# Sample-phase state additions contracted over all 128 partitions, with cleared key rows and a moved `ux`

A Trainium2 kernel in raw Bass, reviewed for correctness before it was run.

## The reference

~~~python
import math
import jax, jax.numpy as jnp
from jax import lax
import numpy as np
D_MODEL = 1024
BATCH = 1
SEQ = 512
DEPTH = 2
DEC_BATCH = 8
DEC_SEQ = 4
PAST_LEN = 4096
PAGE_SIZE = 128
ML_HEADS = 4
ML_DK = 64
ML_DV = 64
ML_W = ML_HEADS * ML_DV
GD_HEADS = 4
GD_DK = 128
GD_DV = 128
GD_KW = GD_HEADS * GD_DK
GD_VW = GD_HEADS * GD_DV
GD_CONV = 4
GD_CONV_CH = 2 * GD_KW + GD_VW
HG_HEADS = 4
HG_DK = 64
HG_DV = 64
HG_W = HG_HEADS * HG_DV
MIX_W = ML_W + GD_VW + HG_W
D_FF = -(-8 * D_MODEL // (3 * 256)) * 256
CHUNK = 64
EPS = 1e-6
NEG = -1e30
IN_SIZES = (ML_HEADS * ML_DK, ML_HEADS * ML_DK, ML_W, ML_W, ML_HEADS, ML_HEADS,
            GD_KW, GD_KW, GD_VW, GD_VW, GD_HEADS, GD_HEADS,
            HG_HEADS * HG_DK, HG_HEADS * HG_DK, HG_W, HG_W)
IN_WIDTH = sum(IN_SIZES)
kernel_name = 'hymba_style_mlstm_gdn_hgrn2_step'
def _split_points():
    pts, acc = [], 0
    for s in IN_SIZES[:-1]:
        acc += s
        pts.append(acc)
    return pts
def _rmsnorm(x, w):
    xf = x.astype(jnp.float32)
    return xf * lax.rsqrt(jnp.mean(xf * xf, axis=-1, keepdims=True) + EPS) * w.astype(jnp.float32)
def _head_norm(o, w):
    return o * lax.rsqrt(jnp.mean(o * o, axis=-1, keepdims=True) + EPS) * w.astype(jnp.float32)
def _l2norm(x):
    return x * lax.rsqrt(jnp.sum(x * x, axis=-1, keepdims=True) + EPS)
def _heads(a, h):
    b, t, _ = a.shape
    return jnp.transpose(a.reshape(b, t, h, -1), (0, 2, 1, 3))
def _merge(a):
    b, h, t, d = a.shape
    return jnp.transpose(a, (0, 2, 1, 3)).reshape(b, t, h * d)
def _chunk_len(t):
    return CHUNK if t % CHUNK == 0 else t
def _to_chunks(a, L):
    b, h, t = a.shape[:3]
    return jnp.moveaxis(a.reshape((b, h, t // L, L) + a.shape[3:]), 2, 0)
def _from_chunks(a):
    a = jnp.moveaxis(a, 0, 2)
    b, h, nc, L, d = a.shape
    return a.reshape(b, h, nc * L, d)
def _masked_exp(mask, logw):
    return jnp.where(mask, jnp.exp(jnp.where(mask, logw, 0.0)), 0.0)
def _mlstm_scan(q, k, v, logi, logf, C0, n0, m0):
    L = _chunk_len(q.shape[2])
    causal = jnp.tril(jnp.ones((L, L), bool))
    def step(carry, inp):
        C, n, m = carry
        qc, kc, vc, li, lf = inp
        b = jnp.cumsum(lf, axis=-1)
        inter = b + m[..., None]
        draw = b[..., :, None] - b[..., None, :] + li[..., None, :]
        mt = jnp.maximum(inter, jnp.max(jnp.where(causal, draw, NEG), axis=-1))
        w_inter = jnp.exp(inter - mt)
        qk = jnp.einsum('bhtd,bhsd->bhts', qc, kc) * _masked_exp(causal, draw - mt[..., None])
        num = w_inter[..., None] * jnp.einsum('bhtd,bhde->bhte', qc, C) + jnp.einsum('bhts,bhse->bhte', qk, vc)
        den = w_inter * jnp.einsum('bhtd,bhd->bht', qc, n) + jnp.sum(qk, axis=-1)
        h = num / jnp.maximum(jnp.abs(den), jnp.exp(-mt))[..., None]
        m_new = mt[..., -1]
        bl = b[..., -1]
        w_c = jnp.exp(bl + m - m_new)
        ks = kc * jnp.exp(bl[..., None] - b + li - m_new[..., None])[..., None]
        C_new = w_c[..., None, None] * C + jnp.einsum('bhsd,bhse->bhde', ks, vc)
        n_new = w_c[..., None] * n + jnp.sum(ks, axis=2)
        return (C_new, n_new, m_new), h
    xs = tuple(_to_chunks(a, L) for a in (q, k, v, logi, logf))
    (C, n, m), h = lax.scan(step, (C0, n0, m0), xs)
    return _from_chunks(h), C, n, m
def _gdn_scan(q, k, v, g, beta, S0):
    L = _chunk_len(q.shape[2])
    incl = jnp.tril(jnp.ones((L, L), bool))
    strict = jnp.tril(jnp.ones((L, L), bool), -1)
    eye = jnp.eye(L, dtype=jnp.float32)
    def step(S, inp):
        qc, kc, vc, gc, bc = inp
        d = jnp.cumsum(gc, axis=-1)
        gam = _masked_exp(incl, d[..., :, None] - d[..., None, :])
        a = jnp.where(strict, bc[..., :, None] * jnp.einsum('bhtd,bhsd->bhts', kc, kc) * gam, 0.0)
        rhs = jnp.concatenate([vc * bc[..., None], kc * (bc * jnp.exp(d))[..., None]], axis=-1)
        sol = lax.linalg.triangular_solve(a + eye, rhs, left_side=True, lower=True)
        w_v, w_k = sol[..., :GD_DV], sol[..., GD_DV:]
        u = w_v - jnp.einsum('bhld,bhde->bhle', w_k, S)
        attn = jnp.einsum('bhtd,bhsd->bhts', qc, kc) * gam
        o = jnp.einsum('bhtd,bhde->bhte', qc * jnp.exp(d)[..., None], S) + jnp.einsum('bhts,bhse->bhte', attn, u)
        dl = d[..., -1]
        S_new = jnp.exp(dl)[..., None, None] * S + jnp.einsum(
            'bhsd,bhse->bhde', kc * jnp.exp(dl[..., None] - d)[..., None], u)
        return S_new, o
    xs = tuple(_to_chunks(a, L) for a in (q, k, v, g, beta))
    S, o = lax.scan(step, S0, xs)
    return _from_chunks(o), S
def _hgrn_scan(q, logf, k, i, S0):
    L = _chunk_len(q.shape[2])
    incl = jnp.tril(jnp.ones((L, L), bool))[:, :, None]
    def step(S, inp):
        qc, lfc, kc, ic = inp
        bc = jnp.cumsum(lfc, axis=2)
        dec = _masked_exp(incl, bc[:, :, :, None, :] - bc[:, :, None, :, :])
        attn = jnp.einsum('bhtc,bhsc,bhtsc->bhts', qc, kc, dec)
        o = jnp.einsum('bhtc,bhce->bhte', qc * jnp.exp(bc), S) + jnp.einsum('bhts,bhse->bhte', attn, ic)
        bl = bc[:, :, -1]
        S_new = jnp.exp(bl)[..., None] * S + jnp.einsum('bhsc,bhse->bhce', kc * jnp.exp(bl[:, :, None] - bc), ic)
        return S_new, o
    xs = tuple(_to_chunks(a, L) for a in (q, logf, k, i))
    S, o = lax.scan(step, S0, xs)
    return _from_chunks(o), S
def _block(x, C0, n0, m0, S_gd0, buf0, S_hg0, lb, norm1_w, w_in, ml_i_bias, ml_f_bias, ml_norm_w,
           gd_conv_w, gd_A_log, gd_dt_bias, gd_norm_w, hg_norm_w, w_out, norm2_w, w_gate_up, w_down):
    f32 = jnp.float32
    dt = x.dtype
    T = x.shape[1]
    h = _rmsnorm(x, norm1_w).astype(dt)
    proj = jnp.einsum('btd,de->bte', h, w_in).astype(f32)
    (ml_q, ml_k, ml_v, ml_o, ml_i, ml_f,
     gd_q, gd_k, gd_v, gd_g, gd_a, gd_b,
     hg_q, hg_f, hg_i, hg_g) = jnp.split(proj, _split_points(), axis=-1)
    q = _heads(ml_q, ML_HEADS)
    k = _heads(ml_k, ML_HEADS) * (ML_DK ** -0.5)
    v = _heads(ml_v, ML_HEADS)
    logi = jnp.swapaxes(ml_i + ml_i_bias.astype(f32), 1, 2)
    logf = jnp.swapaxes(jax.nn.log_sigmoid(ml_f + ml_f_bias.astype(f32)), 1, 2)
    h_ml, C, n, m = _mlstm_scan(q, k, v, logi, logf, C0.astype(f32), n0.astype(f32), m0.astype(f32))
    h_ml = jax.nn.sigmoid(_heads(ml_o, ML_HEADS)) * h_ml
    y_ml = _merge(_head_norm(h_ml, ml_norm_w))
    conv_in = jnp.concatenate([gd_q, gd_k, gd_v], axis=-1)
    full = jnp.concatenate([buf0.astype(f32), conv_in], axis=1)
    cw = gd_conv_w.astype(f32)
    conv = jax.nn.silu(sum(full[:, j:j + T] * cw[j] for j in range(GD_CONV)))
    new_buf = full[:, T:]
    cq, ck, cv = jnp.split(conv, [GD_KW, 2 * GD_KW], axis=-1)
    q = _l2norm(_heads(cq, GD_HEADS)) * (GD_DK ** -0.5)
    k = _l2norm(_heads(ck, GD_HEADS))
    v = _heads(cv, GD_HEADS)
    g = -jnp.exp(gd_A_log.astype(f32)) * jax.nn.softplus(gd_a + gd_dt_bias.astype(f32))
    beta = jax.nn.sigmoid(gd_b)
    o_gd, S_gd = _gdn_scan(q, k, v, jnp.swapaxes(g, 1, 2), jnp.swapaxes(beta, 1, 2), S_gd0.astype(f32))
    y_gd = _merge(_head_norm(o_gd, gd_norm_w) * jax.nn.silu(_heads(gd_g, GD_HEADS)))
    lbh = lb.reshape(HG_HEADS, 1, HG_DK)
    z = _heads(hg_f, HG_HEADS)
    sz = jax.nn.sigmoid(z)
    logf_hg = jnp.log(lbh + (1.0 - lbh) * sz)
    k_hg = (1.0 - lbh) * (1.0 - sz)
    q_hg = jax.nn.silu(_heads(hg_q, HG_HEADS))
    i_hg = _heads(hg_i, HG_HEADS)
    o_hg, S_hg = _hgrn_scan(q_hg, logf_hg, k_hg, i_hg, S_hg0.astype(f32))
    y_hg = _merge(_head_norm(o_hg, hg_norm_w) * jax.nn.silu(_heads(hg_g, HG_HEADS)))
    mix = jnp.concatenate([y_ml, y_gd, y_hg], axis=-1).astype(dt)
    x = x + jnp.einsum('bte,ed->btd', mix, w_out)
    h2 = _rmsnorm(x, norm2_w).astype(dt)
    gate, up = jnp.split(jnp.einsum('btd,df->btf', h2, w_gate_up), 2, axis=-1)
    x = x + jnp.einsum('btf,fd->btd', jax.nn.silu(gate) * up, w_down)
    return x, C, n, m, S_gd, new_buf, S_hg
def _trunk(x, states, lb, weights, final_norm_w):
    C, n, m, S_gd, buf, S_hg = states
    (norm1_w, w_in, ml_i_bias, ml_f_bias, ml_norm_w, gd_conv_w, gd_A_log, gd_dt_bias, gd_norm_w,
     hg_norm_w, w_out, norm2_w, w_gate_up, w_down) = weights
    outs = []
    for l in range(DEPTH):
        x, *new = _block(x, C[l], n[l], m[l], S_gd[l], buf[l], S_hg[l], lb[l], norm1_w[l], w_in[l],
                         ml_i_bias[l], ml_f_bias[l], ml_norm_w[l], gd_conv_w[l], gd_A_log[l], gd_dt_bias[l],
                         gd_norm_w[l], hg_norm_w[l], w_out[l], norm2_w[l], w_gate_up[l], w_down[l])
        outs.append(new)
    y = _rmsnorm(x, final_norm_w).astype(x.dtype)
    st = [jnp.stack([o[i] for o in outs]).astype(x.dtype) for i in range(6)]
    return (y, *st)
def setup_inputs(seed: int = 0) -> dict:
    key = jax.random.key(seed)
    ks = jax.random.split(key, 24)
    f32 = jnp.float32
    def nrm(k, shape, scale):
        return jax.random.normal(k, shape, f32) * scale
    dt = jnp.exp(jax.random.uniform(ks[14], (DEPTH, GD_HEADS), f32, math.log(1e-3), math.log(0.1)))
    return {
        'x_prompt': nrm(ks[0], (BATCH, SEQ, D_MODEL), 1.0),
        'x_sample': nrm(ks[1], (DEC_BATCH, DEC_SEQ, D_MODEL), 1.0),
        'state_mlstm_C': nrm(ks[2], (DEPTH, DEC_BATCH, ML_HEADS, ML_DK, ML_DV), 0.1),
        'state_mlstm_n': jnp.abs(nrm(ks[3], (DEPTH, DEC_BATCH, ML_HEADS, ML_DK), 0.1)),
        'state_mlstm_m': nrm(ks[4], (DEPTH, DEC_BATCH, ML_HEADS), 0.5),
        'state_gdn_S': nrm(ks[5], (DEPTH, DEC_BATCH, GD_HEADS, GD_DK, GD_DV), 0.1),
        'state_gdn_conv': nrm(ks[6], (DEPTH, DEC_BATCH, GD_CONV - 1, GD_CONV_CH), 1.0),
        'state_hgrn_S': nrm(ks[7], (DEPTH, DEC_BATCH, HG_HEADS, HG_DK, HG_DV), 0.3),
        'norm1_w': 1.0 + nrm(ks[8], (DEPTH, D_MODEL), 0.02),
        'w_in': nrm(ks[9], (DEPTH, D_MODEL, IN_WIDTH), D_MODEL ** -0.5),
        'ml_i_bias': nrm(ks[10], (DEPTH, ML_HEADS), 0.1),
        'ml_f_bias': 3.0 + 3.0 * jax.random.uniform(ks[11], (DEPTH, ML_HEADS), f32),
        'ml_norm_w': 1.0 + nrm(ks[12], (DEPTH, ML_DV), 0.02),
        'gd_conv_w': nrm(ks[13], (DEPTH, GD_CONV, GD_CONV_CH), GD_CONV ** -0.5),
        'gd_A_log': jnp.log(jax.random.uniform(ks[15], (DEPTH, GD_HEADS), f32, 1.0, 16.0)),
        'gd_dt_bias': dt + jnp.log(-jnp.expm1(-dt)),
        'gd_norm_w': 1.0 + nrm(ks[16], (DEPTH, GD_DV), 0.02),
        'hg_lower_bounds': nrm(ks[17], (DEPTH, HG_HEADS * HG_DK), 0.1),
        'hg_norm_w': 1.0 + nrm(ks[18], (DEPTH, HG_DV), 0.02),
        'w_out': nrm(ks[19], (DEPTH, MIX_W, D_MODEL), MIX_W ** -0.5),
        'norm2_w': 1.0 + nrm(ks[20], (DEPTH, D_MODEL), 0.02),
        'w_gate_up': nrm(ks[21], (DEPTH, D_MODEL, 2 * D_FF), D_MODEL ** -0.5),
        'w_down': nrm(ks[22], (DEPTH, D_FF, D_MODEL), D_FF ** -0.5),
        'final_norm_w': 1.0 + nrm(ks[23], (D_MODEL,), 0.02),
    }
def reference(x_prompt, x_sample, state_mlstm_C, state_mlstm_n, state_mlstm_m, state_gdn_S, state_gdn_conv,
              state_hgrn_S, norm1_w, w_in, ml_i_bias, ml_f_bias, ml_norm_w, gd_conv_w, gd_A_log, gd_dt_bias,
              gd_norm_w, hg_lower_bounds, hg_norm_w, w_out, norm2_w, w_gate_up, w_down, final_norm_w):
    f32 = jnp.float32
    probs = jax.nn.softmax(hg_lower_bounds.astype(f32), axis=0)
    lb = jnp.cumsum(probs, axis=0) - probs[0]
    weights = (norm1_w, w_in, ml_i_bias, ml_f_bias, ml_norm_w, gd_conv_w, gd_A_log, gd_dt_bias, gd_norm_w,
               hg_norm_w, w_out, norm2_w, w_gate_up, w_down)
    B = x_prompt.shape[0]
    zero_states = (jnp.zeros((DEPTH, B, ML_HEADS, ML_DK, ML_DV), f32),
                   jnp.zeros((DEPTH, B, ML_HEADS, ML_DK), f32),
                   jnp.zeros((DEPTH, B, ML_HEADS), f32),
                   jnp.zeros((DEPTH, B, GD_HEADS, GD_DK, GD_DV), f32),
                   jnp.zeros((DEPTH, B, GD_CONV - 1, GD_CONV_CH), f32),
                   jnp.zeros((DEPTH, B, HG_HEADS, HG_DK, HG_DV), f32))
    y_prompt, p_C, p_n, p_m, p_S, p_conv, p_H = _trunk(x_prompt, zero_states, lb, weights, final_norm_w)
    sample_states = (state_mlstm_C, state_mlstm_n, state_mlstm_m, state_gdn_S, state_gdn_conv, state_hgrn_S)
    y_sample, s_C, s_n, s_m, s_S, s_conv, s_H = _trunk(x_sample, sample_states, lb, weights, final_norm_w)
    return (y_prompt, y_sample, p_C, p_n, p_m, p_S, p_conv, p_H, s_C, s_n, s_m, s_S, s_conv, s_H)
_drawn_inputs = setup_inputs
def setup_inputs(seed=0):
    import zlib
    import numpy as np
    out = dict(_drawn_inputs(seed))
    spreads = {}
    factors = {'ml_norm_w': 13.414,
     'gd_norm_w': 12.957,
     'hg_norm_w': 7.52,
     'norm2_w': 2.942,
     'final_norm_w': 8.462}
    for name, (base, spread) in spreads.items():
        noise = np.random.default_rng([zlib.crc32(name.encode()), seed]).standard_normal(out[name].shape)
        drawn = base * np.exp(spread * noise) if base else spread * noise
        out[name] = __import__('jax').numpy.asarray(drawn.astype(out[name].dtype))
    for name, factor in factors.items():
        out[name] = (out[name] * factor).astype(out[name].dtype)
    return out
~~~

## The kernel before

This version passed the check below.

Parts that the change does not touch are left out, as marked.

~~~python
from contextlib import ExitStack, contextmanager
import numpy as np
import concourse.bass as bass
from concourse import mybir
F32 = mybir.dt.float32
F32R = mybir.dt.float32r
U32 = mybir.dt.uint32
ALU = mybir.AluOpType
ACT = mybir.ActivationFunctionType
AX = mybir.AxisListType
P = 128
D, SEQ, DEPTH, NSEQ, DSEQ = 1024, 512, 2, 8, 4
SAMP = NSEQ * DSEQ
TOK = SEQ + SAMP
HALF = TOK // 2
NT = SEQ // P + 1
H = 4
DKM, DKG, DKH = 64, 128, 64
CONV = 4
GT = 3 * H * DKG // P
KT = D // P
FF = 2816
FT = FF // P
MIX = H * (DKM + DKG + DKH)
EPS = 1e-6
LEVELS = 7
TINY = 2.0 ** -63
NEVER = -1e4
ML_QK, ML_VO, GD_QKV, GD_G, HG_QF, HG_IG = 0, 512, 1032, 2568, 3088, 3600
GROUP = 520
# ... lines 31 to 33 left out
LI, LF, GG, BETA = 0, 4, 8, 12
ARENA = 21240
SLOTS = 11
SEM0 = 110
EXP_LN = "natural_log_exp_and_others"
# ... lines 39 to 64 left out
class Signals:
    def __init__(self, nc):
        self.nc, self.named = nc, {}
    def __getitem__(self, name):
        if name not in self.named:
            self.named[name] = self.nc.alloc_semaphore(name, num=SEM0 + len(self.named))
        return self.named[name]
@contextmanager
def phase(nc):
# ... lines 74 to 76 left out
    for s in sig.named.values():
        nc.release_semaphore(s)
# ... lines 79 to 83 left out
class Memory:
    def __init__(self, nc, stack, const_at, n_const):
# ... lines 86 to 88 left out
        self.all = stack.enter_context(nc.sbuf_tensor("sbuf", [P, self.arena], F32))
        self.area, self.tensors = None, 0
        self.top = 0
        self.bank = [stack.enter_context(nc.psum_tensor(f"bank{i}", [P, 512], F32)) for i in range(8)]
# ... lines 93 to 127 left out
    def tensor(self, shape, dtype):
        self.tensors += 1
        with self.nc.sbuf_tensor(f"arena{self.tensors}", [P] + list(shape), dtype) as t:
# ... lines 131 to 265 left out
HALF_OF = (slice(0, HALF), slice(HALF, TOK))
# ... lines 267 to 326 left out
def input_phase(nc, m, d, l):
# ... lines 328 to 342 left out
    OLD = NSEQ * (CONV - 1)
    NF = 5
    FLAT = ((1, GD_G, 520), (0, ML_VO, 520), (2, HG_IG, 512))
    widths = [512] * NF + [w for _, _, w in FLAT]
    PER = 5
    parts = ExitStack()
    FIRST = 4 * NF
# ... lines 350 to 698 left out
def sample_states(m):
    m.top = m.gdF_at
    st = {"S_gd": m.take(H, NSEQ, DKG), "C_ml": m.take(2, NSEQ, DKM + 1), "S_hg": m.take(2, NSEQ, DKH),
          "m_ml": m.take(NSEQ, H).rearrange("p b h -> p h b")}
    st["n_rows"] = m.take(P)
    assert m.top <= m.gdC_at
    return st
def load_states(sp, m, d, l, st, sig):
# ... lines 707 to 720 left out
STORES = 16 * (4 * H + 1)
# ... lines 722 to 737 left out
HALVES = tuple((odd, slice(64 * odd, 64 * odd + 64)) for odd in range(2))
def chunk_phase(nc, m, st, nseq, c, d=None, l=None, prompt=None):
    sample = c is None
    L = DSEQ if sample else P
    T = nseq * L
    nl = 2 if sample else LEVELS
    W = H * T
    tile = NT - 1 if sample else None
    upto = m.c("upto_s" if sample else "upto", T)[:, 0:T]
    same = m.c("same_s" if sample else "ones", T)[:, 0:T]
    endsel = m.c("end_s", T)
    ident = m.c("ident", T)[:, 0:T]
    ones = m.c("ones")
    rows = layer_rows(m)
    def low(lv):
        return m.c(f"low{lv}", T)[:, 0:T]
    def up(lv):
        return m.c(f"up{lv}", T)[:, 0:T]
    def heads(ap, n=None):
        return ap.rearrange("p (h n) -> p h n", h=H)
    def over_heads(mask):
        return bc(mask.unsqueeze(1), mask.shape[0], H, mask.shape[1])
    def per_head(col, n):
        return bc(col.unsqueeze(2), col.shape[0], H, n)
    m.top = m.arena
    padded = m.take(6, H, T)
    mq, mqw, hq, hqe = (padded[:, i] for i in range(4))
    lq = [padded[:, 4], padded[:, 5]]
    t4 = lambda: m.take(H, T)
    tv = lambda: m.take(H, DKG)
    kn, qn, EA, EB, X, Y, kd, qd, edb = (t4() for _ in range(9))
    A = EA
    at = m.top
    AM = [t4(), t4()]
    first = m.top
    m.take(5, H * DKG)
    spot = lambda i, n: m.view(first + i * H * DKG, H, n)
    sqk, r = spot(0, T), spot(0, DKG)
    sqq, u = spot(1, T), spot(1, DKG)
    p1 = spot(2, T)
    ug, og = spot(3, T), m.view(first + 3 * H * DKG, H * DKG)
    Dg, kdec = spot(4, T), spot(4, DKG)
    vS = m.take(H, 2, T)
    oS = m.take(H * DKG)
    gates = m.take(16)
    dcol, ddc, kfac, msg, nbeta = m.take(12), m.take(4), m.take(4), m.take(4), m.take(4)
    hk, bH, hlf, hkd, mk = (m.take(2, T) for _ in range(5))
    hkdT, mks = (m.take(2 * P), m.take(2 * P)) if sample else \
        (a.rearrange("p x t -> p (x t)") for a in (hkd, mk))
    lev = m.take(nl, 2, T)
    lk = [m.take(2, T) for _ in range(2)]
    hacc, htmp = t4(), [t4(), t4()]
    hms, hog = m.take(4), m.take(H * DKH)
    vext = m.take(H, DKM + 1)
    ua, ma, M, mW = t4(), t4(), t4(), t4()
    wexp = t4()
    bcol, acol, gend, emt, den, mms, kw = (m.take(12 if i == 0 else 4) for i in range(7))
    mog = m.take(H * DKM)
    m_sq = m.take(H * DKM) if sample else hlf.rearrange("p x t -> p (x t)")
    lbm, lbn = m.take(2), m.take(2)
    mix = m.take(MIX) if sample else m.view(at, MIX)
    if sample:
        kqx = m.take(H, nseq, 2, T)
        hqx, mqx = m.take(2, nseq, 2, T), m.take(2, nseq, 2, T)
        mnum, hnum = m.take(H, DKM + 1), m.take(H, DKH)
        ux = m.take(nseq, H * DKG)
        end_w = m.take(2, nseq)
        hx = m.view(m.tokp_at + 2 * nseq * DKG, H, nseq, DKH)
        vx = m.view(m.tokp_at + 2 * nseq * DKG + H * nseq * DKH, H, nseq, DKM + 1)
        seqcol = m.c("seq_of_column").rearrange("p (b t) -> p b t", b=nseq)
        seqrow = m.c("seq_of_row", T)
    M0, M1, H0, H1, G0, G1, G2, G3 = m.bank
    if sample:
        gt = lambda a, z: m.gdC[:, a:z, :]
        mlF, hgF = (lambda a, z: m.mlF[:, a:z, SEQ:]), (lambda a, z: m.hgF[:, a:z, SEQ:])
        tk = lambda g, a, z: m.tokp[0:T, tile, g, a:z]
        gates_src = m.gates[0:T, tile, :]
        hTc = m.hT[:, :, SEQ:]
    else:
        gt = lambda a, z: m.gdF[:, a:z, bass.ds(c * P + (CONV - 1), P)]
        mlF = lambda a, z: m.mlF[:, a:z, bass.ds(c * P, P)]
        hgF = lambda a, z: m.hgF[:, a:z, bass.ds(c * P, P)]
        tk = lambda g, a, z: m.tokp[:, bass.ds(c, 1), g, a:z].rearrange("p o n -> p (o n)")
        gates_src = m.gates[:, bass.ds(c, 1), :].rearrange("p o n -> p (o n)")
# ... lines 822 to 828 left out
    def seqs(ap):
        return ap.rearrange("p x (b j) -> p x b j", b=nseq)
    mcol = m.mcol_s if sample else m.mcol
    with phase(nc) as (sig, block):
# ... lines 833 to 839 left out
        def _(act):
# ... lines 841 to 849 left out
            def norm(i):
                b, sq = ((G0, sqk), (G1, sqq))[i]
                act.wait_ge(sig["norm_sums"], i + 1)
                act.activation(flat(sq), b[:, 0:W], ACT.Ln, bias=EPS).then_inc(sig["norm_ln"], 1)
# ... lines 854 to 878 left out
            act.wait_ge(sig["ml_arows"], 1)
            act.copy(flat(ma), M0[:, 0:W]).then_inc(sig["ml_a_taken"], 1)
            act.wait_ge(sig["gd_X0"], 1)
            act.copy(flat(X[0:T]), G2[0:T, 0:W]).then_inc(sig["X_ready"], 1)
# ... lines 883 to 885 left out
            def inverse(lv):
# ... lines 887 to 889 left out
                act.wait_ge(sig["inv_p1"], lv)
                act.copy(flat(p1[0:T]), G0[0:T, 0:W]).then_inc(sig["inv_p1_taken"], 1)
            def hg_decays():
                act.wait_ge(sig["lev"], 2 * nl)
# ... lines 894 to 898 left out
            def decayed_keys():
                act.wait_ge(sig["k_turned"], 1)
                act.wait_ge(sig["gd_kfac"], 1)
                for h in range(H):
                    act.activation(kdec[0:T, h], G3[0:T, h * DKG:(h + 1) * DKG], ACT.Copy, scale=kfac[0:T, h:h + 1]
                                   ).then_inc(sig["gd_kdec"], 1)
            def ml_weights():
# ... lines 906 to 915 left out
            if sample:
# ... lines 917 to 920 left out
                act.wait_ge(sig["gd_x"], 1)
                for b in range(nseq):
                    act.activation(hx[0:T, :, b], heads(tk(2, I2, I2 + H * DKH)), ACT.Copy, scale=seqrow[:, b:b + 1])
                    act.activation(vx[0:T, :, b], vext[0:T], ACT.Copy, scale=seqrow[:, b:b + 1]
                                   ).then_inc(sig["values_spread"], 1)
            for lv in range(3, nl):
                inverse(lv)
            act.wait_ge(sig["ml_kwD"], 1)
            act.activation(kw[0:T], kw[0:T], ACT.Exp).then_inc(sig["ml_kw"], 1)
            act.wait_ge(sig["ml_mt"], 1)
            act.activation(emt[0:T], mcol[0:T, :], ACT.Exp, scale=-1.0).then_inc(sig["ml_emt"], 1)
            act.wait_ge(sig["gd_kS"], 1)
            act.copy(oS[0:T], G3[T:2 * T, :]).then_inc(sig["oS_taken"], 1)
            def both_heads(out, bank, n, ready, done):
                act.wait_ge(sig[ready], 1)
                for odd in range(2):
                    act.copy(out[0:T, odd::2], bank[odd * T:(odd + 1) * T, 0:2 * n].rearrange("p (j n) -> p j n", j=2)
                             ).then_inc(sig[done], 1)
            def spread(seqs_of):
                for b in seqs_of:
                    act.activation(ux[0:T, b], flat(u[0:T]), ACT.Copy, scale=seqrow[:, b:b + 1]
                                   ).then_inc(sig["u_spread"], 1)
            both_heads(mnum, M1, DKM + 1, "ml_num", "ml_num_taken")
            act.wait_ge(sig["gd_u"], 1)
            act.copy(flat(u[0:T]), G1[0:T, :]).then_inc(sig["u_ready"], 1)
            act.wait_ge(sig["hg_k_turned"], 1)
            act.copy(hkdT[0:T, :], H1[0:T, 0:2 * P]).then_inc(sig["hg_kT"], 1)
            act.wait_ge(sig["u_ready"], 1)
            spread(range(4))
            act.wait_ge(sig["ml_h"], H)
            head_squares(heads(m_sq[0:T, :]), heads(mog[0:T, :]), mms[0:T], "ml")
            rstd(mms[0:T], DKM, "ml_ms", "ml_rstd")
            spread(range(4, nseq))
            both_heads(hnum, H0, DKH, "hg_o", "hg_o_taken")
            act.wait_ge(sig["gd_o"], 1)
            head_squares(heads(og[0:T, :]), heads(G2[0:T, :]), msg[0:T], "gd")
            rstd(msg[0:T], DKG, "gd_ms", "gd_rstd")
            act.wait_ge(sig["hg_o_taken"], 2)
            head_squares(heads(hog[0:T, :]), hnum[0:T], hms[0:T], "hg")
            rstd(hms[0:T], DKH, "hg_ms", "hg_rstd")
            act.wait_ge(sig["mix_turned"], 1)
            act.copy(hTc[:, 2:6, :], M1[:, 0:W].rearrange("p (k t) -> p k t", k=4))
        @block.gpsimd
        def _(pool):
            def mul(out, a, b):
                return pool.tensor_tensor(out, a, b, ALU.mult)
            def blocks(lv):
                pool.wait_ge(sig["gd_A"], H)
                if lv > 2:
                    pool.wait_ge(sig["inv_p1"], lv - 2)
                mul(AM[lv % 2][0:T], A[0:T], over_heads(low(lv))).then_inc(sig["AM_ready"], 1)
            if sample:
                pool.memset(padded, 0.0).then_inc(sig["padding"], 1)
                pool.memset(vS[:, :, 1], 0.0).then_inc(sig["v_padding"], 1)
                pool.wait_ge(sig["padding"], 1)
            pool.wait_ge(sig["gates_taken"], 1)
            mul(ug[0:T], over_heads(upto), per_head(gg, T)).then_inc(sig["gd_ug"], 1)
            pool.wait_ge(sig["ml_acol"], 1)
            mul(ua[0:T], over_heads(ident), per_head(acol[0:T], T)).then_inc(sig["ml_ua_ready"], 1)
            pool.wait_ge(sig["gd_EB"], 1)
            mul(EB[0:T], EB[0:T], over_heads(upto)).then_inc(sig["gd_EBm"], 1)
            blocks(1)
            if nl > 2:
                blocks(2)
            pool.tensor_copy(vext[0:T, :, 0:DKM], heads(tk(0, V0, V0 + H * DKM))).then_inc(sig["ml_v"], 1)
            pool.memset(vext[0:T, :, DKM:], 1.0).then_inc(sig["ml_v"], 1)
            if sample:
                pool.wait_ge(sig["ml_v"], 2)
            pool.wait_ge(sig["gd_edb"], 1)
            pool.wait_ge(sig["gd_kn"], 1)
            mul(kd, kn, edb).then_inc(sig["gd_kd"], 1)
            if sample:
                pool.wait_ge(sig["gd_qn"], 1)
            mul(qd, qn, edb).then_inc(sig["gd_qd"], 1)
            if sample:
                pool.wait_ge(sig["gd_kd"], 1)
                pool.wait_ge(sig["gd_qd"], 1)
                for h in range(H):
                    mul(kqx[:, h, :, 0], bc(kd[:, h].unsqueeze(1), P, nseq, T), seqcol)
                    x = mul(kqx[:, h, :, 1], bc(qd[:, h].unsqueeze(1), P, nseq, T), seqcol)
                x.then_inc(sig["gd_x"], 1)
                pool.wait_ge(sig["gd_x"], 1)
            def ml_mask():
                pool.wait_ge(sig["ml_E"], 1)
                mul(mW[0:T], mW[0:T], over_heads(upto)).then_inc(sig["ml_W"], 1)
            for s in range(1, nl + 1):
                if 2 < s + 2 < nl:
                    blocks(s + 2)
                pool.wait_ge(sig["hg_masked"], s + 1)
                if s > 1:
                    pool.wait_ge(sig["hg_sum"], s - 1)
                pool.tensor_tensor(hacc[0:T], hacc[0:T], htmp[s % 2][0:T], ALU.add).then_inc(sig["hg_sum"], 1)
                if s == 2:
                    ml_mask()
            if sample:
                pool.wait_ge(sig["ml_W"], 1)
                pool.wait_ge(sig["hg_qe"], 2)
                pool.wait_ge(sig["ml_qw"], 2)
                for ready, out, src in (("mqx_ready", mqx, mqw), ("hqx_ready", hqx, hqe)):
                    for h in range(H):
                        x = mul(out[:, h // 2, :, h % 2], bc(src[:, h].unsqueeze(1), P, nseq, T), seqcol)
                    x.then_inc(sig[ready], 1)
        @block.vector
        def _(dve):
# ... lines 1025 to 1037 left out
            dve.wait_ge(sig["ml_bcols"], 1)
            dve.tensor_copy(bcol[0:T, 0:4], M1[0:T, 0:4]).then_inc(sig["ml_b"], 1)
            dve.tensor_copy(bcol[:, 8:12], M1[:, 8:12]).then_inc(sig["ml_b"], 1)
            dve.wait_ge(sig["ml_b"], 2)
            tt(acol[0:T], li, bcol[0:T, 0:4], ALU.subtract).then_inc(sig["ml_acol"], 1)
            dve.tensor_scalar(nbeta[0:T], beta, -1.0, None, ALU.mult).then_inc(sig["nbeta"], 1)
            dve.wait_ge(sig["gd_dcols"], 1)
            dve.tensor_copy(dcol[0:T, 0:8], G3[0:T, 0:8]).then_inc(sig["dcol_taken"], 1)
            for j in range(2):
                z = hgF(2 + j, 3 + j).rearrange("p a t -> p (a t)")
                dve.tensor_scalar(hk[:, j], z, lbn[:, j:j + 1], lbm[:, j:j + 1], ALU.mult, ALU.add
                                  ).then_inc(sig["hg_k"], 1)
            dve.wait_ge(sig["dcol_taken"], 1)
            tt(ddc[0:T], dcol[0:T, 4:8], dcol[0:T, 0:4], ALU.subtract).then_inc(sig["gd_dd"], 1)
            if sample:
                dve.wait_ge(sig["norm_ready"], 1)
                mul(kn, gt(4, 8), sqk).then_inc(sig["gd_kn"], 1)
            dve.wait_ge(sig["gd_drows"], 1)
            tt(Dg[0:T], G2[0:T, 0:W].rearrange("p (h t) -> p h t", h=H), per_head(dcol[0:T, 0:4], T), ALU.subtract
               ).then_inc(sig["gd_D"], 1)
            dve.wait_ge(sig["gd_D"], 1)
            dve.tensor_scalar(EA[0:T], Dg[0:T], 0.0, None, ALU.max).then_inc(sig["gd_Dmax"], 1)
            dve.tensor_scalar(EB[0:T], Dg[0:T], 0.0, None, ALU.min).then_inc(sig["gd_Dmin"], 1)
            dve.wait_ge(sig["logf"], 1)
            if sample:
                dve.tensor_copy(seqs(bH)[:, :, :, 0], seqs(hlf)[:, :, :, 0]).then_inc(sig["hg_b"], 1)
                for t in range(1, L):
                    dve.wait_ge(sig["hg_b"], t)
                    tt(seqs(bH)[:, :, :, t], seqs(bH)[:, :, :, t - 1], seqs(hlf)[:, :, :, t], ALU.add
                       ).then_inc(sig["hg_b"], 1)
            else:
                for j in range(2):
                    dve.tensor_tensor_scan(bH[:, j], ones[:, 0:T], hlf[:, j], 0.0, ALU.mult, ALU.add
                                           ).then_inc(sig["hg_b"], 1)
            dve.wait_ge(sig["gd_kk"], 1)
            dve.wait_ge(sig["gd_EA"], 1)
            for h in range(H):
                dve.scalar_tensor_tensor(out=A[0:T, h], in0=G0[0:T, h * T:(h + 1) * T], scalar=beta[:, h:h + 1],
                                         in1=EA[0:T, h], op0=ALU.mult, op1=ALU.mult).then_inc(sig["gd_A"], 1)
            dve.wait_ge(sig["gd_A"], H)
# ... lines 1078 to 1085 left out
            for lv in range(nl):
                if lv == nl // 2:
                    dve.wait_ge(sig["gd_kq"], 1)
                    dve.wait_ge(sig["gd_EBm"], 1)
                    mul(EB[0:T], heads(G1[0:T, 0:W]), EB[0:T]).then_inc(sig["gd_att"], 1)
                n = 1 << (lv + 1)
                v = bH.rearrange("p x (k n) -> p x k n", n=n)
# ... lines 1093 to 1095 left out
                tt(o[:, :, :, n // 2:], v[:, :, :, n // 2:], mid, ALU.subtract).then_inc(sig["lev"], 1)
            tt(seqs(hkd), seqs(bH), bc(seqs(bH)[:, :, :, L - 1:L], P, 2, nseq, L), ALU.subtract
               ).then_inc(sig["hg_dl"], 1)
            mp = st["m_ml"]
            def ml_maxima():
# ... lines 1101 to 1115 left out
                dve.tensor_scalar(mW[0:T], mW[0:T], 0.0, None, ALU.max).then_inc(sig["ml_D"], 1)
                tt(seqs(wexp), seqs(M), bc(mp.unsqueeze(3), P, H, nseq, L), ALU.subtract).then_inc(sig["ml_wD"], 1)
            def ml_columns():
                last_M = M[:, :, T - 1]
# ... lines 1120 to 1132 left out
                dve.wait_ge(sig["hg_eb"], 1)
                for odd, half in HALVES:
                    mul(hqe[half, odd::2, :], hq[half, odd::2, :], bH[half]).then_inc(sig["hg_qe"], 1)
                dve.wait_ge(sig["hg_ekd"], 1)
                mul(hkd, hk, hkd).then_inc(sig["hg_kd"], 1)
            def ml_decayed():
                dve.wait_ge(sig["ml_wexp"], 1)
                for odd, half in HALVES:
                    mul(mqw[half, odd::2, :], mq[half, odd::2, :], wexp[half, odd::2, :]).then_inc(sig["ml_qw"], 1)
            def ml_scores():
                dve.wait_ge(sig["ml_scores"], 1)
                dve.wait_ge(sig["ml_W"], 1)
                mul(mW[0:T], heads(M0[0:T, 0:W]), mW[0:T]).then_inc(sig["ml_P"], 1)
            def delta_targets():
                dve.wait_ge(sig["gd_kS"], 1)
                mul(r[0:T], heads(G3[0:T, :]), per_head(nbeta[0:T], DKG)).then_inc(sig["gd_r"], 1)
            def ml_keys():
                dve.wait_ge(sig["ml_k_turned"], 1)
                dve.wait_ge(sig["ml_kw"], 1)
                mul(heads(mks[0:T, :]), heads(M0[0:T, 0:2 * P]), per_head(kw[0:T], DKM)).then_inc(sig["ml_ks"], 1)
            def inverse(lv):
                dve.wait_ge(sig["inv_p2"], lv)
                tt(X[0:T], X[0:T], heads(G1[0:T, 0:W]), ALU.subtract).then_inc(sig["X_ready"], 1)
            def masked(s):
                dve.wait_ge(sig["hg_scores"], s + 1)
                dst = hacc if s == 0 else htmp[s % 2]
                if s > 2:
                    dve.wait_ge(sig["hg_sum"], s - 2)
                mul(dst[0:T], heads((H0, H1)[s % 2][0:T, 0:W]), over_heads(ident if s == 0 else up(s - 1))
                    ).then_inc(sig["hg_masked"], 1)
            def level_operands(lv):
                dve.wait_ge(sig["lev_ready"], 1)
                if lv >= 2:
                    dve.wait_ge(sig["hg_scores"], lv)
                for odd, half in HALVES:
                    mul(lq[lv % 2][half, odd::2, :], hq[half, odd::2, :], lev[half, lv]).then_inc(sig["lq"], 1)
                mul(lk[lv % 2], hk, lev[:, lv]).then_inc(sig["lq"], 1)
            masked(0)
            if sample:
                dve.wait_ge(sig["n_turned"], 1)
                dve.tensor_copy(st["C_ml"][:, :, :, DKM:],
                                H1[:, 0:2 * NSEQ].rearrange("p (b j x) -> p j b x", j=2, x=1)).then_inc(sig["n_placed"], 1)
                inverse(1)
                level_operands(0)
# ... lines 1177 to 1213 left out
            S = st["S_gd"]
            dve.wait_ge(sig["gd_kS"], 1)
            for h in range(H):
                e = seqs(edb)[:, h, :, L - 1]
                mul(S[:, h], S[:, h], bc(e.unsqueeze(2), P, nseq, DKG)).then_inc(sig["gd_decayed"], 1)
            dve.wait_ge(sig["ml_num_taken"], 2)
            num = mnum[0:T]
# ... lines 1221 to 1235 left out
            def ml_addition(i):
# ... lines 1237 to 1239 left out
                tt(C[:, j, 4 * q:4 * q + 4], C[:, j, 4 * q:4 * q + 4],
                   (M0, H1)[i % 2][:, 0:4 * (DKM + 1)].rearrange("p (b n) -> p b n", b=4), ALU.add
                   ).then_inc(sig["ml_state"], 1)
            def gd_addition(i):
# ... lines 1244 to 1246 left out
                tt(S[:, h, 4 * q:4 * q + 4], S[:, h, 4 * q:4 * q + 4],
                   (G3, G0, G1)[i % 3][:, :].rearrange("p (b n) -> p b n", b=4), ALU.add
                   ).then_inc(sig["gd_state"], 1)
            def hg_addition(j):
                dve.wait_ge(sig["hg_decayed"], j + 1)
                dve.wait_ge(sig["hg_delta"], j + 1)
                tt(Sh[:, j], Sh[:, j], (H1, M0)[j][:, :].rearrange("p (b n) -> p b n", b=nseq), ALU.add
                   ).then_inc(sig["hg_state"], 1)
            def normed(out, src, ms, weight, name):
# ... lines 1256 to 1260 left out
            for j in range(2):
                mul(C[:, j], C[:, j], bc(end_w[:, j].unsqueeze(2), P, nseq, DKM + 1)).then_inc(sig["ml_decayed"], 1)
            dve.wait_ge(sig["hg_o"], 1)
            for j in range(2):
                e = seqs(bH)[:, j, :, L - 1]
                mul(Sh[:, j], Sh[:, j], bc(e.unsqueeze(2), P, nseq, DKH)).then_inc(sig["hg_decayed"], 1)
            for i in range(4):
                ml_addition(i)
# ... lines 1269 to 1285 left out
        def _(pe):
# ... lines 1287 to 1306 left out
            pe.matmul(G3[0:T, 0:4], upto, gg, start=True, stop=True)
            pe.matmul(G3[0:T, 4:8], same, gg, start=True, stop=True).then_inc(sig["gd_dcols"], 1)
            if sample:
                pe.wait_ge(sig["squares"], 1)
                pe.matmul(G0[:, 0:W], ones, flat(sqk), start=True, stop=True).then_inc(sig["norm_sums"], 1)
            pe.wait_ge(sig["gd_ug"], 1)
            pe.matmul(G2[:, 0:W], ones[0:T, :], flat(ug[0:T]), start=True, stop=True).then_inc(sig["gd_drows"], 1)
            if sample:
                pe.wait_ge(sig["squares"], 2)
                pe.matmul(G1[:, 0:W], ones, flat(sqq), start=True, stop=True).then_inc(sig["norm_sums"], 1)
            pe.wait_ge(sig["gd_kn"], 1)
            per_h(G0, T, lambda h: kn[:, h], lambda h: kn[:, h], "gd_kk")
            pe.wait_ge(sig["ml_ua_ready"], 1)
            pe.matmul(M0[:, 0:W], ones[0:T, :], flat(ua[0:T]), start=True, stop=True).then_inc(sig["ml_arows"], 1)
            pe.wait_ge(sig["dcol_taken"], 1)
            turn(G3, kn, H, "k_turned")
# ... lines 1323 to 1334 left out
            def scores(s):
# ... lines 1336 to 1344 left out
                a, b = (hk, hq) if s == 0 else (lk[(s - 1) % 2], lq[(s - 1) % 2])
                pairs((H0, H1)[s % 2], a, b, "hg_scores")
            def ml_products():
                pe.wait_ge(sig["ml_a_taken"], 1)
                pe.wait_ge(sig["ml_q"], 2)
                pe.wait_ge(sig["ml_k"], 1)
                pairs(M0, mk, mq, "ml_scores")
            def ml_max_columns():
                pe.wait_ge(sig["ml_M"], 4)
# ... lines 1354 to 1356 left out
            def ml_key_turn():
                pe.wait_ge(sig["ml_P"], 1)
                turn(M0, mk, 2, "ml_k_turned")
            def ml_output():
                pe.wait_ge(sig["ml_P"], 1)
# ... lines 1362 to 1366 left out
                for j in range(2):
                    out = M1[0:2 * T, j * n1:(j + 1) * n1]
                    for b in range(nseq):
                        pe.matmul(out, mqx[:, j, b].rearrange("p o t -> p (o t)"), st["C_ml"][:, j, b],
                                  start=(b == 0), stop=False)
# ... lines 1372 to 1375 left out
            def delta_products():
# ... lines 1377 to 1381 left out
                for h in range(H):
                    out = G3[0:2 * T, h * DKG:(h + 1) * DKG]
                    pe.matmul(out, vS[:, h].rearrange("p z t -> p (z t)"), m.c("ident"), start=True, stop=False)
                    for b in range(nseq):
                        mm = pe.matmul(out, kqx[:, h, b].rearrange("p z t -> p (z t)"), st["S_gd"][:, h, b],
                                       start=False, stop=(b == nseq - 1))
                mm.then_inc(sig["gd_kS"], 1)
            def inverse(lv, *between):
# ... lines 1390 to 1394 left out
                if lv == 1:
                    pe.wait_ge(sig["gd_A"], H)
                per_h(G0, T, lambda h: AM[lv % 2][0:T, h], lambda h: X[0:T, h], "inv_p1")
                for s in between:
                    scores(s)
# ... lines 1400 to 1402 left out
                else:
                    pe.wait_ge(sig["Y_taken"], lv - 1)
                per_h(G1, T, lambda h: Y[0:T, h], lambda h: p1[0:T, h], "inv_p2")
            def hg_key_turn():
                pe.wait_ge(sig["hg_kd"], 1)
                pe.wait_ge(sig["hg_masked"], nl + 1)
                turn(H1, hkd, 2, "hg_k_turned")
            def hg_output():
                pe.wait_ge(sig["hg_qe"], 2)
# ... lines 1412 to 1414 left out
                for j in range(2):
                    out = H0[0:2 * T, j * DKH:(j + 1) * DKH]
                    for b in range(nseq):
                        pe.matmul(out, hqx[:, j, b].rearrange("p o t -> p (o t)"), st["S_hg"][:, j, b],
                                  start=(b == 0), stop=False)
# ... lines 1420 to 1424 left out
            def delta_values():
                pe.wait_ge(sig["gd_r"], 1)
                pe.wait_ge(sig["X_ready"], nl)
                per_h(G1, DKG, lambda h: X[0:T, h], lambda h: r[0:T, h], "gd_u")
            def gd_output():
                pe.wait_ge(sig["gd_X0"], 1)
                pe.wait_ge(sig["X_ready"], 1)
                pe.wait_ge(sig["oS_taken"], 1)
                pe.matmul(G2[0:T, :], ident, oS[0:T], start=True, stop=False)
                pe.wait_ge(sig["u_ready"], 1)
                for h in range(H):
                    mm = pe.matmul(G2[0:T, h * DKG:(h + 1) * DKG], EB[0:T, h], u[0:T, h], start=False, stop=(h == H - 1))
                mm.then_inc(sig["gd_o"], 1)
            def ml_additions():
                pe.wait_ge(sig["ml_ks"], 1)
                pe.wait_ge(sig["hg_kT"], 1)
                pe.wait_ge(sig["values_spread"], nseq)
                for i in range(H):
                    j, q = i // 2, i % 2
                    if i >= 2:
                        pe.wait_ge(sig["ml_state"], i - 1)
                    for odd, half in HALVES:
                        mm = pe.matmul((M0, H1)[i % 2][half, 0:4 * n1], mks[0:T, j * P + 64 * odd:j * P + 64 * odd + 64],
                                       vx[0:T, 2 * j + odd, 4 * q:4 * q + 4].rearrange("p b n -> p (b n)"),
                                       start=True, stop=True)
                    mm.then_inc(sig["ml_delta"], 1)
            def gd_additions():
                for i in range(2 * H):
                    h, q = i % H, i // H
                    pe.wait_ge(sig["u_spread"], 4 * q + 4)
                    if i == 0:
                        pe.wait_ge(sig["gd_r"], 1)
                        pe.wait_ge(sig["oS_taken"], 1)
                    if i == 2:
                        pe.wait_ge(sig["u_ready"], 1)
                    if i >= 3:
                        pe.wait_ge(sig["gd_state"], i - 2)
                    pe.matmul((G3, G0, G1)[i % 3][:, :], kdec[0:T, h],
                              ux[0:T, 4 * q:4 * q + 4, h * DKG:(h + 1) * DKG], start=True, stop=True
                              ).then_inc(sig["gd_delta"], 1)
            def hg_additions():
                pe.wait_ge(sig["ml_state"], H)
                for j in range(2):
                    for odd, half in HALVES:
                        mm = pe.matmul((H1, M0)[j][half, :], hkdT[0:T, j * P + 64 * odd:j * P + 64 * odd + 64],
                                       hx[0:T, 2 * j + odd].rearrange("p b n -> p (b n)"), start=True, stop=True)
                    mm.then_inc(sig["hg_delta"], 1)
            inverse(1, 0)
            scores(1)
            scores(2)
            ml_products()
            ml_max_columns()
            delta_products()
            ml_key_turn()
            ml_output()
            delta_values()
            hg_key_turn()
            hg_output()
            gd_output()
            ml_additions()
            gd_additions()
            hg_additions()
            pe.wait_ge(sig["ml_mt"], 1)
            pe.wait_ge(sig["ml_h"], H)
# ... lines 1489 to 1494 left out
            for k, kt in enumerate((0, 1, 6, 7)):
                mm = pe.transpose(M0[:, k * T:(k + 1) * T], mix[0:T, kt * P:(kt + 1) * P], ident)
            mm.then_inc(sig["mix_turned"], 1)
CHUNKS = SEQ // P
def recurrence_phase(nc, m, d, l):
    T, W = P, H * P
# ... lines 1501 to 1524 left out
    def merged(ap):
        return ap.rearrange("p a b -> p (a b)")
    m.top = m.arena
    t4 = lambda: m.take(H, T)
    two = lambda make: [make(), make()]
    hqp, mqp = t4(), t4()
    lk = two(lambda: m.take(2, T))
    X, att, qd, kdec, bv, hacc = (two(t4) for _ in range(6))
    hqe, hkd = (two(lambda: m.take(2, T)) for _ in range(2))
    ebl = two(lambda: m.take(2, 1))
    edb, Dg, Y = t4(), t4(), t4()
    A = two(t4)
# ... lines 1537 to 1543 left out
    wexp, mqw = m.take(2, T), m.take(2, T)
    mks, hkdT = m.take(2 * P), m.take(2 * P)
    vext = m.take(H, DKM + 1)
    mog, sq = m.take(H * DKM), m.take(H * DKG)
# ... lines 1548 to 1555 left out
    mcol = m.mcol
    n1 = DKM + 1
    B0, B1, B2, B3, B4, B5, B6, B7 = (b[:, :] for b in m.bank)
    at = lambda c: slice(c * P, (c + 1) * P)
# ... lines 1560 to 1562 left out
    PER = {"p1": 6, "p1_taken": 6, "p2": 6, "turned": 5, "Y": 5, "X": 7, "An": 4, "kdec": 4, "bv": 4, "r": 4,
# ... lines 1564 to 1566 left out
    with phase(nc) as (sig, block):
# ... lines 1568 to 1571 left out
        def _(pe):
# ... lines 1573 to 1654 left out
            def value_turn(c):
                pe.wait_ge(*done("kdec", c))
                turn(B2, lambda h: gd(8, c)[:, h], H, "v_turned")
            def ml_products(c):
# ... lines 1659 to 1700 left out
            def ml_delta(c):
                pe.wait_ge(*done("mks", c))
                for j in range(2):
                    mm = pe.matmul(B7[:, 2 * j * n1:(2 * j + 2) * n1], mks[:, j * P:(j + 1) * P],
# ... lines 1705 to 1722 left out
            def hg_delta(c):
                pe.wait_ge(*done("hkdT", c))
                for j in range(2):
                    mm = pe.matmul(B6[:, 256 + j * P:256 + (j + 1) * P], hkdT[:, j * P:(j + 1) * P],
# ... lines 1727 to 1813 left out
        def _(act):
# ... lines 1815 to 1886 left out
            def decayed_keys(c):
# ... lines 1888 to 1890 left out
                for h in range(H):
                    act.activation(kdec[c % 2][:, h], B2[:, h * DKG:(h + 1) * DKG], ACT.Copy, scale=kfac[:, c, h:h + 1]
                                   ).then_inc(sig["kdec"], 1)
            def weighted_values(c):
                act.wait_ge(*done("v_turned", c))
# ... lines 1896 to 1951 left out
            def hg_keys(c):
                act.wait_ge(*done("hk_turned", c))
                if c > 0:
                    act.wait_ge(*done("hg_delta", c - 1))
                act.copy(hkdT, B6[:, 256:512]).then_inc(sig["hkdT"], 1)
            def mix_out(c):
                act.wait_ge(*done("mix_turned", c, 1))
# ... lines 1959 to 2045 left out
        def _(dve):
# ... lines 2047 to 2116 left out
            def ml_differences(c):
# ... lines 2118 to 2121 left out
                if c > 0:
                    dve.wait_ge(*done("mks", c - 1))
                tt(kw, acol[:, c], M[:, :, T - 1], ALU.subtract).then_inc(sig["kwD"], 1)
                dve.wait_ge(*done("wexp", c))
# ... lines 2126 to 2184 left out
            def ml_keys(c):
                dve.wait_ge(*done("mk_turned", c))
                dve.wait_ge(*done("kw", c))
                if c > 0:
                    dve.wait_ge(*done("ml_delta", c - 1))
                mul(heads(mks), heads(B7[:, 0:2 * P]), per_head(kw, DKM)).then_inc(sig["mks"], 1)
            def gd_state(c):
                dve.wait_ge(*done("gd_delta", c))
# ... lines 2193 to 2327 left out
def output_phase(nc, m, d, l, st):
    one = bass.ds(l, 1)
    OUT, UP = D // 512, FF // 256
# ... lines 2331 to 2596 left out
_INS = ["x_prompt", "x_sample", "state_mlstm_C", "state_mlstm_n", "state_mlstm_m", "state_gdn_S", "state_gdn_conv",
# ... lines 2598 to 2604 left out
_OUTS = [("y_prompt", (1, SEQ, D)), ("y_sample", (NSEQ, DSEQ, D))] + _states("p", 1) + _states("s", NSEQ)
def kernel(**inputs):
# ... lines 2607 to 2613 left out
    for name, a in arrays.items():
        d[name[3:]] = nc.dram_tensor(name, a.shape, mybir.dt.from_np(a.dtype), kind="ExternalInput").ap()
    for name, shape in _OUTS:
        d[name] = nc.dram_tensor("out_" + name, shape, F32, kind="ExternalOutput").ap()
# ... lines 2618 to 2621 left out
~~~

## The change

The sample phase adds to its three recurrent states with matmuls that contracted over only the T = 32 sample rows. This version lets them contract over all 128 partitions. The stationary operands `kdec`, `mks` and `hkdT` are zeroed first, so rows past T contribute nothing. The moving operand `ux` is placed over buffers the prompt recurrence has filled, while `hx` and `vx` stay over the prompt's part of `tokp`.

~~~diff
--- before.py
+++ after.py
@@ -760,8 +760,10 @@
     def per_head(col, n):
         return bc(col.unsqueeze(2), col.shape[0], H, n)
     m.top = m.arena
     padded = m.take(6, H, T)
+    m.top = m.arena + 3 * H * P
+    ux = m.take(nseq, H * DKG)
     mq, mqw, hq, hqe = (padded[:, i] for i in range(4))
     lq = [padded[:, 4], padded[:, 5]]
     t4 = lambda: m.take(H, T)
     tv = lambda: m.take(H, DKG)
@@ -799,9 +801,8 @@
     if sample:
         kqx = m.take(H, nseq, 2, T)
         hqx, mqx = m.take(2, nseq, 2, T), m.take(2, nseq, 2, T)
         mnum, hnum = m.take(H, DKM + 1), m.take(H, DKH)
-        ux = m.take(nseq, H * DKG)
         end_w = m.take(2, nseq)
         hx = m.view(m.tokp_at + 2 * nseq * DKG, H, nseq, DKH)
         vx = m.view(m.tokp_at + 2 * nseq * DKG + H * nseq * DKH, H, nseq, DKM + 1)
         seqcol = m.c("seq_of_column").rearrange("p (b t) -> p b t", b=nseq)
@@ -943,8 +944,9 @@
             both_heads(mnum, M1, DKM + 1, "ml_num", "ml_num_taken")
             act.wait_ge(sig["gd_u"], 1)
             act.copy(flat(u[0:T]), G1[0:T, :]).then_inc(sig["u_ready"], 1)
             act.wait_ge(sig["hg_k_turned"], 1)
+            act.wait_ge(sig["keys_cleared"], 2)
             act.copy(hkdT[0:T, :], H1[0:T, 0:2 * P]).then_inc(sig["hg_kT"], 1)
             act.wait_ge(sig["u_ready"], 1)
             spread(range(4))
             act.wait_ge(sig["ml_h"], H)
@@ -971,8 +973,9 @@
                 mul(AM[lv % 2][0:T], A[0:T], over_heads(low(lv))).then_inc(sig["AM_ready"], 1)
             if sample:
                 pool.memset(padded, 0.0).then_inc(sig["padding"], 1)
                 pool.memset(vS[:, :, 1], 0.0).then_inc(sig["v_padding"], 1)
+                pool.memset(kdec, 0.0).then_inc(sig["kdec_cleared"], 1)
                 pool.wait_ge(sig["padding"], 1)
             pool.wait_ge(sig["gates_taken"], 1)
             mul(ug[0:T], over_heads(upto), per_head(gg, T)).then_inc(sig["gd_ug"], 1)
             pool.wait_ge(sig["ml_acol"], 1)
@@ -998,8 +1001,10 @@
                 for h in range(H):
                     mul(kqx[:, h, :, 0], bc(kd[:, h].unsqueeze(1), P, nseq, T), seqcol)
                     x = mul(kqx[:, h, :, 1], bc(qd[:, h].unsqueeze(1), P, nseq, T), seqcol)
                 x.then_inc(sig["gd_x"], 1)
+                for x in (mks, hkdT):
+                    pool.memset(x, 0.0).then_inc(sig["keys_cleared"], 1)
                 pool.wait_ge(sig["gd_x"], 1)
             def ml_mask():
                 pool.wait_ge(sig["ml_E"], 1)
                 mul(mW[0:T], mW[0:T], over_heads(upto)).then_inc(sig["ml_W"], 1)
@@ -1052,8 +1057,9 @@
             if sample:
                 dve.wait_ge(sig["norm_ready"], 1)
                 mul(kn, gt(4, 8), sqk).then_inc(sig["gd_kn"], 1)
             dve.wait_ge(sig["gd_drows"], 1)
+            dve.wait_ge(sig["kdec_cleared"], 1)
             tt(Dg[0:T], G2[0:T, 0:W].rearrange("p (h t) -> p h t", h=H), per_head(dcol[0:T, 0:4], T), ALU.subtract
                ).then_inc(sig["gd_D"], 1)
             dve.wait_ge(sig["gd_D"], 1)
             dve.tensor_scalar(EA[0:T], Dg[0:T], 0.0, None, ALU.max).then_inc(sig["gd_Dmax"], 1)
@@ -1147,8 +1153,9 @@
                 dve.wait_ge(sig["gd_kS"], 1)
                 mul(r[0:T], heads(G3[0:T, :]), per_head(nbeta[0:T], DKG)).then_inc(sig["gd_r"], 1)
             def ml_keys():
                 dve.wait_ge(sig["ml_k_turned"], 1)
+                dve.wait_ge(sig["keys_cleared"], 2)
                 dve.wait_ge(sig["ml_kw"], 1)
                 mul(heads(mks[0:T, :]), heads(M0[0:T, 0:2 * P]), per_head(kw[0:T], DKM)).then_inc(sig["ml_ks"], 1)
             def inverse(lv):
                 dve.wait_ge(sig["inv_p2"], lv)
@@ -1443,10 +1450,10 @@
                     j, q = i // 2, i % 2
                     if i >= 2:
                         pe.wait_ge(sig["ml_state"], i - 1)
                     for odd, half in HALVES:
-                        mm = pe.matmul((M0, H1)[i % 2][half, 0:4 * n1], mks[0:T, j * P + 64 * odd:j * P + 64 * odd + 64],
-                                       vx[0:T, 2 * j + odd, 4 * q:4 * q + 4].rearrange("p b n -> p (b n)"),
+                        mm = pe.matmul((M0, H1)[i % 2][half, 0:4 * n1], mks[:, j * P + 64 * odd:j * P + 64 * odd + 64],
+                                       vx[:, 2 * j + odd, 4 * q:4 * q + 4].rearrange("p b n -> p (b n)"),
                                        start=True, stop=True)
                     mm.then_inc(sig["ml_delta"], 1)
             def gd_additions():
                 for i in range(2 * H):
@@ -1458,17 +1465,17 @@
                     if i == 2:
                         pe.wait_ge(sig["u_ready"], 1)
                     if i >= 3:
                         pe.wait_ge(sig["gd_state"], i - 2)
-                    pe.matmul((G3, G0, G1)[i % 3][:, :], kdec[0:T, h],
-                              ux[0:T, 4 * q:4 * q + 4, h * DKG:(h + 1) * DKG], start=True, stop=True
+                    pe.matmul((G3, G0, G1)[i % 3][:, :], kdec[:, h],
+                              ux[:, 4 * q:4 * q + 4, h * DKG:(h + 1) * DKG], start=True, stop=True
                               ).then_inc(sig["gd_delta"], 1)
             def hg_additions():
                 pe.wait_ge(sig["ml_state"], H)
                 for j in range(2):
                     for odd, half in HALVES:
-                        mm = pe.matmul((H1, M0)[j][half, :], hkdT[0:T, j * P + 64 * odd:j * P + 64 * odd + 64],
-                                       hx[0:T, 2 * j + odd].rearrange("p b n -> p (b n)"), start=True, stop=True)
+                        mm = pe.matmul((H1, M0)[j][half, :], hkdT[:, j * P + 64 * odd:j * P + 64 * odd + 64],
+                                       hx[:, 2 * j + odd].rearrange("p b n -> p (b n)"), start=True, stop=True)
                     mm.then_inc(sig["hg_delta"], 1)
             inverse(1, 0)
             scores(1)
             scores(2)
~~~

## The check

The check is the build for the chip, then a run in the instruction-level simulator with its race detector on. The run must end, and the outputs must be finite and agree with the reference within bounds. The ways it can end:

A. it passes
B. a data race: two accesses to the same memory (SBUF, PSUM or DRAM) that nothing orders, a PSUM bank conflict among them
C. a semaphore race: a wait that different increments can meet, or an increment or clear that is not ordered with a wait and can change what the wait sees
D. deadlock or hang: instructions wait on each other for ever, whether the build finds the cycle, the simulator stops, or the run times out
E. NaN or inf turns up in an output or on the way
F. wrong values: finite, but they differ from the reference by more than the check allows
G. a read of memory that was never written or still holds another tile's data, or an access out of bounds
H. the build refuses the kernel: no space, an operand or instruction that the hardware rules do not allow, or a check of the builder such as low-precision accumulation
I. the chip stops the program with an error

## The review, before the run

**Stationary operands.**
- `kdec` shares `spot(4)` with `Dg`. Pool clears it at the start. DVE waits on `kdec_cleared` before writing `Dg[0:T]`.
- ACT's `kdec[0:T, h]` write must already follow the DVE reads of `Dg`, which now follow the clear. The path through `k_turned` and `ml_ua_ready` also follows the memset in Pool order. Rows 32..127 stay zero.
- `mks` and `hkdT` have their own `m.take(2 * P)` in the sample case. Pool increments `keys_cleared` twice, and both writers wait for 2. PE sees the clears through `ml_ks` and `hg_kT`. Safe.

**Deadlock.** The `kdec` memset waits on nothing. The key memsets come after the `kqx` multiplies, and `delta_products` needs those before `ml_key_turn` anyway. ACT waits for `gd_x` earlier than for `keys_cleared`. No cycle found.

**Space.** `padded` ends at arena + 768, and `ux` takes arena + 1536 to + 5632. The sum of all sample takes is about 19,250 columns, against `ARENA = 21240`. It fits. Two more semaphore names start from `SEM0 = 110`; the visible names suggest there is room.

**`ux` rows 32..127.** In `recurrence_phase`, `hqp`, `mqp` and the two `lk` take 512 + 512 + 512 = 1536 columns. `X`, `att`, `qd` and `kdec`, two of each, then take 4096. `ux` lies exactly over those eight full-height buffers, so its spare rows hold finite leftovers. The phase boundary orders the accesses.

**`hx` and `vx` rows 32..127.** This place deserves the least trust. Neither is cleared, and ACT writes only `[0:T]`. Zero times a finite leftover is zero, but zero times NaN is NaN.
- `hx` covers `tokp_at` + 2048..4095, and `vx` covers + 4096..6175.
- With `GROUP = 520` and three groups, a `tokp` tile is 1560 columns. The sample tile then begins at 6240, just beyond `vx`, which supports that stride.
- `FLAT` gives group 2 only 512 columns: `(2, HG_IG, 512)`. Columns 512..519 of group 2 then have no visible writer. They fall at tile·1560 + 1552..1559.
- Tile 1's hole is 3112..3119, inside `hx`: head 2, sequence 0, values 40..47.
- Tile 2's hole is 4672..4679, inside `vx`: head 1, sequence 0, columns 56..63.
- Tile 0's hole (1552) and tile 3's (6232) are outside both views.

Before layer 0's sample phase, no shown code writes those columns on partitions 32..127. The simulator fills such memory with NaN. The old `hx[0:T, ...]` and `vx[0:T, ...]` operands never touched them. The new `hx[:, ...]` and `vx[:, ...]` stream them against zero rows of `hkdT` and `mks`, giving NaN in PSUM. `hg_addition` and `ml_addition` would add that into `S_hg` and `C_ml`, which are outputs.

The doubt is in the omitted allocation and input code. A 512-wide group stride, a clear of the tail, or an earlier use of this region would close the hole. With 512 the sample tile would start at 6144 and `vx` would run 32 columns into it, so 520 is likelier.

**Matmul shapes.** K = 128 with M = 64 at output partition 0 or 64 is legal. Widths are 260, 512 and 512, each within a bank. `start=True, stop=True` and the bank rotation are unchanged.

**Numerics.** Apart from NaN, the extra terms are exact zeros.

Chances: A 36%, B 4%, C 1%, D 2%, E 44%, F 2%, G 8%, H 3%, I 0%.

Forecast: E

## The result

The version read memory that it had not written, or went out of bounds.

~~~text
RuntimeError: Attempt to read data for sbuf tensor sbuf (id: 6) accessed memory that's partially uninitialized
~~~

## The repair

A later version passed the same check. Against the failing version:

~~~diff
--- before.py
+++ after.py
@@ -757,18 +757,20 @@
         return ap.rearrange("p (h n) -> p h n", h=H)
     def over_heads(mask):
         return bc(mask.unsqueeze(1), mask.shape[0], H, mask.shape[1])
     def per_head(col, n):
         return bc(col.unsqueeze(2), col.shape[0], H, n)
     m.top = m.arena
     padded = m.take(6, H, T)
     m.top = m.arena + 3 * H * P
     ux = m.take(nseq, H * DKG)
+    hx = m.take(H, nseq, DKH)
+    vx = m.take(H, nseq, DKM + 1)
     mq, mqw, hq, hqe = (padded[:, i] for i in range(4))
     lq = [padded[:, 4], padded[:, 5]]
     t4 = lambda: m.take(H, T)
     tv = lambda: m.take(H, DKG)
     kn, qn, EA, EB, X, Y, kd, qd, edb = (t4() for _ in range(9))
     A = EA
     at = m.top
     AM = [t4(), t4()]
     first = m.top
@@ -793,24 +795,22 @@
     vext = m.take(H, DKM + 1)
     ua, ma, M, mW = t4(), t4(), t4(), t4()
     wexp = t4()
     bcol, acol, gend, emt, den, mms, kw = (m.take(12 if i == 0 else 4) for i in range(7))
     mog = m.take(H * DKM)
     m_sq = m.take(H * DKM) if sample else hlf.rearrange("p x t -> p (x t)")
     lbm, lbn = m.take(2), m.take(2)
     mix = m.take(MIX) if sample else m.view(at, MIX)
     if sample:
-        kqx = m.take(H, nseq, 2, T)
-        hqx, mqx = m.take(2, nseq, 2, T), m.take(2, nseq, 2, T)
+        kqx = m.view(m.tokp_at + 2 * nseq * DKG, H, nseq, 2, T)
+        hqx, mqx = (m.view(m.tokp_at + i * nseq * P, 2, nseq, 2, T) for i in (4, 5))
         mnum, hnum = m.take(H, DKM + 1), m.take(H, DKH)
         end_w = m.take(2, nseq)
-        hx = m.view(m.tokp_at + 2 * nseq * DKG, H, nseq, DKH)
-        vx = m.view(m.tokp_at + 2 * nseq * DKG + H * nseq * DKH, H, nseq, DKM + 1)
         seqcol = m.c("seq_of_column").rearrange("p (b t) -> p b t", b=nseq)
         seqrow = m.c("seq_of_row", T)
     M0, M1, H0, H1, G0, G1, G2, G3 = m.bank
     if sample:
         gt = lambda a, z: m.gdC[:, a:z, :]
         mlF, hgF = (lambda a, z: m.mlF[:, a:z, SEQ:]), (lambda a, z: m.hgF[:, a:z, SEQ:])
         tk = lambda g, a, z: m.tokp[0:T, tile, g, a:z]
         gates_src = m.gates[0:T, tile, :]
         hTc = m.hT[:, :, SEQ:]
~~~

## Which parts matter

Each of these was run through the same check:

- only the part of the repair at lines 766 to 766 (from `mq, mqw, hq, hqe = (padded[:, i] for i in range(4))`) of the failing version: was refused by the build ("IndexError: slice (Some(20796), Some(21820), None) for dimension 1 is out of range [0, 21240] for [128, 21240] /   line 2602, in build: chunk_phase(nc, m, st, NSEQ, None, d, l, prompt) /   line 805, in chunk_phase: hqx, mqx = m.take(2, nseq, 2, T), m.take(2, nseq, 2, T)")

## Why

The failing read is in the operands that the change widened. `ml_additions` now streams `vx[:, 2 * j + odd, 4 * q:4 * q + 4]`, and `hg_additions` streams `hx[:, 2 * j + odd]`, both over all 128 partitions. ACT fills only `hx[0:T, :, b]` and `vx[0:T, :, b]`, with T = 8 · 4 = 32. Rows 32 to 127 therefore hold whatever lay under the views.

The change zeroes rows past T only in the stationary operands `kdec`, `mks` and `hkdT`. Nothing shown clears `hx` or `vx`. Both stay views at `m.tokp_at + 2 * nseq * DKG` and above: `hx` at offsets 2048 to 4095, `vx` at 4096 to 6175. Some of those cells on rows 32 to 127 had never been written, so the simulator refused a matmul operand as "partially uninitialized". The old `[0:T]` operands never reached them.

The tensor name supports this. `self.all` is named "sbuf" and has width `self.arena`. A phase's scratch starts at `m.top = m.arena`, which is the end of that tensor. The refused build of one repair part reports its scratch slice in a tensor 21240 wide, counted from the start of the scratch. So `ux`, `kdec`, `mks` and `hkdT` appear to live in another tensor, and the `tokp` views in "sbuf". The allocator lines are left out, so this is an inference.

The repair moves `hx` and `vx` to `m.take` directly after `ux`. Counted from the arena start, `hx` takes 5632 to 7679 and `vx` 7680 to 9759. In `recurrence_phase`, `bv` and `hacc` fill 5632 to 7679. `hqe`, `hkd`, `ebl`, `edb`, `Dg` and the start of `Y` fill the range under `vx`. The passing check bears out that these leave written data in the spare rows. Finite leftovers times zero rows add nothing. This cures the read, and the sums stay right provided those leftovers are finite.

The rest of the repair makes room. In the failing version the takes before `kqx` end at 14620, and all takes end at 19248. Adding `hx` (2048) and `vx` (2080) puts `kqx` at 18748 to 20795 and `hqx` at 20796 to 21819, past 21240. That is exactly the slice in the `IndexError` of the first part run alone.

Moving `kqx`, `hqx` and `mqx` (4096 columns) onto `tokp` offsets 2048 to 6143 frees the space. Cells left unwritten there do no harm to them, because Pool writes them on every partition before the PE reads them. `ux`, the clears and their waits are unchanged.

The evidence does not settle which cells were unwritten. With `tokp` groups 520 wide, the 512-wide group 2 may leave eight-column holes. One falls in `vx` head 1, sequence 0, which `ml_additions` reads at i = 0, odd = 1. With 512-wide groups, the sample tile would start at 6144 and `vx` would cover 32 of its columns, whose rows past 32 might be unwritten. In PE code order `ml_additions` precedes `hg_additions`, but the message names neither. No run moves `hx` and `vx` separately.

## On a chip

Possibly: the unwritten cells would hold whatever was left in SBUF, and the zeroed rows of `mks` and `hkdT` cancel it only if it is finite; a NaN or infinity pattern would put NaN into the recurrent states. This rests on the code and on ordinary floating-point arithmetic. Nothing shown says what unwritten SBUF holds on a chip.

## The review in hindsight

The review named the cause: `hx` and `vx` are written only on `[0:T]`, read on all rows, and lie over `tokp` cells that may never have been written. It chose the wrong letter, E at 44% against 8% for G.

The step that went wrong is "The new `hx[:, ...]` and `vx[:, ...]` stream them against zero rows of `hkdT` and `mks`, giving NaN in PSUM." It assumed that the unwritten bytes would be consumed as NaN and surface downstream. The simulator stopped at the read itself and reported partially uninitialized memory. An SBUF operand of a matmul such as these that contains cells with no writer is itself a read of memory never written, which is case G, whatever value would follow.

The eight-column hole was reasoned with real numbers, but the run does not confirm that it is the exact place. The space count was right: the recount gives 19248, and the refused part's slice begins and ends where the same takes put `hqx`. The check of `ux` over the recurrence buffers also held, since the repair leaves `ux` where it was.

## What to carry to other kernels

When a matmul is widened to contract over more partitions, list the writers of every added row of both operands. Zeroing one operand does not license unwritten memory in the other, because the simulator refuses the read itself, and zero times a leftover NaN or infinity is not zero. For scratch laid over an older buffer, check the writers of that buffer on every added row and in padded or short column groups. Recount the arena before moving a buffer to safer ground: here the two added takes alone put the refused slice 580 columns past the end.
